# A change to a kernel

A Trainium2 kernel in raw Bass. Each change is traced through the code before it is run; then its result is given, and at the end why.

## The inputs

From the reference program:

~~~python
D_MODEL = 1024
BATCH = 1
SEQ = 256
DEPTH = 2
ATTN_HEAD_DIM = 64
ATTN_HEADS = D_MODEL // (2 * ATTN_HEAD_DIM)
ATTN_WIDTH = ATTN_HEADS * 2 * ATTN_HEAD_DIM
Q_BLOCK = 128
NUM_BUCKETS = 32
MAX_EXACT = NUM_BUCKETS // 2
MAX_DISTANCE = 128
SSD_D_INNER = 2 * D_MODEL
SSD_HEAD_DIM = 64
SSD_HEADS = SSD_D_INNER // SSD_HEAD_DIM
SSD_GROUPS = 4
SSD_D_STATE = 128
SSD_CONV = 4
SSD_CHUNK = 128
SSD_CONV_DIM = SSD_D_INNER + 2 * SSD_GROUPS * SSD_D_STATE
SSD_IN_DIM = 2 * SSD_D_INNER + 2 * SSD_GROUPS * SSD_D_STATE + SSD_HEADS
FFN_DIM = D_MODEL * 7 // 2
N_EXPERTS = 8
TOP_K = 2
NORM_EPS = 1e-6
kernel_name = "hybrid_diffattn_ssd_moe"
_drawn_inputs = setup_inputs
def setup_inputs(seed: int = 0) -> dict:
    key = jax.random.key(seed)
    ks = iter(jax.random.split(key, 40))
    n_even = (DEPTH + 1) // 2
    n_odd = DEPTH // 2
    def nrm(shape, scale):
        return jax.random.normal(next(ks), shape, jnp.float32) * scale
    def gain(shape):
        return 1.0 + nrm(shape, 0.02)
    dt0 = jnp.exp(jax.random.uniform(next(ks), (n_odd, SSD_HEADS), jnp.float32)
                  * (math.log(0.1) - math.log(0.001)) + math.log(0.001))
    dt_bias = dt0 + jnp.log(-jnp.expm1(-dt0))
    a_log = jnp.log(jax.random.uniform(next(ks), (n_odd, SSD_HEADS), jnp.float32, minval=1.0, maxval=16.0))
    return {
        "x": nrm((BATCH, SEQ, D_MODEL), 1.0),
        "rel_bias": nrm((NUM_BUCKETS, ATTN_HEADS), 0.5),
        "norm_mix": gain((DEPTH, D_MODEL)),
        "norm_ffn": gain((DEPTH, D_MODEL)),
        "attn_w_in": nrm((n_even, D_MODEL, 3 * ATTN_WIDTH), D_MODEL ** -0.5),
        "attn_q_gain": gain((n_even, ATTN_HEAD_DIM)),
        "attn_k_gain": gain((n_even, ATTN_HEAD_DIM)),
        "attn_lambda": nrm((n_even, 4, ATTN_HEAD_DIM), 0.1),
        "attn_subln": gain((n_even, 2 * ATTN_HEAD_DIM)),
        "attn_w_out": nrm((n_even, ATTN_WIDTH, D_MODEL), ATTN_WIDTH ** -0.5),
        "ffn_w_gate": nrm((n_even, D_MODEL, FFN_DIM), D_MODEL ** -0.5),
        "ffn_w_up": nrm((n_even, D_MODEL, FFN_DIM), D_MODEL ** -0.5),
        "ffn_w_down": nrm((n_even, FFN_DIM, D_MODEL), FFN_DIM ** -0.5),
        "ssd_w_in": nrm((n_odd, D_MODEL, SSD_IN_DIM), D_MODEL ** -0.5),
        "ssd_conv_w": nrm((n_odd, SSD_CONV, SSD_CONV_DIM), SSD_CONV ** -0.5),
        "ssd_conv_b": nrm((n_odd, SSD_CONV_DIM), 0.02),
        "ssd_dt_bias": dt_bias,
        "ssd_a_log": a_log,
        "ssd_d": gain((n_odd, SSD_HEADS)),
        "ssd_norm": gain((n_odd, SSD_D_INNER)),
        "ssd_w_out": nrm((n_odd, SSD_D_INNER, D_MODEL), SSD_D_INNER ** -0.5),
        "moe_router": nrm((n_odd, D_MODEL, N_EXPERTS), D_MODEL ** -0.5),
        "moe_w_gate": nrm((n_odd, N_EXPERTS, D_MODEL, FFN_DIM), D_MODEL ** -0.5),
        "moe_w_up": nrm((n_odd, N_EXPERTS, D_MODEL, FFN_DIM), D_MODEL ** -0.5),
        "moe_w_down": nrm((n_odd, N_EXPERTS, FFN_DIM, D_MODEL), FFN_DIM ** -0.5),
    }
def setup_inputs(seed=0):
    import zlib
    import numpy as np
    out = dict(_drawn_inputs(seed))
    spreads = {}
    factors = {}
    for name, (base, spread) in spreads.items():
        noise = np.random.default_rng([zlib.crc32(name.encode()), seed]).standard_normal(out[name].shape)
        drawn = base * np.exp(spread * noise) if base else spread * noise
        out[name] = __import__('jax').numpy.asarray(drawn.astype(out[name].dtype))
    for name, factor in factors.items():
        out[name] = (out[name] * factor).astype(out[name].dtype)
    return out
~~~

## The kernel

This version passes the check below. Parts that the changes do not touch are left out, as marked.

~~~python
import math
from contextlib import ExitStack
import numpy as np
import concourse.bass as bass
from concourse import mybir
F32 = mybir.dt.float32
F32R = mybir.dt.float32r
I32 = mybir.dt.int32
ALU = mybir.AluOpType
ACT = mybir.ActivationFunctionType
AX_X = mybir.AxisListType.X
P = 128
D = 1024
KD = D // P
T = 256
TT = T // P
# ... lines 17 to 25 left out
E = 8
SLOTS = 96
PASSES = 3
JOBS = E * PASSES
# ... lines 30 to 46 left out
NORM_MIX, NORM_FFN, CONV_B, SSD_NORM, SUBLN, Q_GAIN, K_GAIN = 0, 16, 32, 56, 72, 73, 74
# ... lines 48 to 86 left out
class Chain:
    def __init__(self, eng, sem):
        self.eng, self.sem, self.n = eng, sem, 0
    def link(self, ins):
        self.n += 1
        ins.then_inc(self.sem, 1)
        self.eng.wait_ge(self.sem, self.n)
# ... lines 94 to 98 left out
    def plan(self, name, bank, tile=None):
# ... lines 100 to 156 left out
def hybrid_trunk(nc, x, rel_bias, norm_mix, norm_ffn, attn_w_in, attn_q_gain, attn_k_gain, attn_lambda,
# ... lines 158 to 167 left out
    with ExitStack() as ctx:
        def sb(name, shape, dt=F32):
            return ctx.enter_context(nc.sbuf_tensor(name, shape, dt))
        def sem(name):
            return ctx.enter_context(nc.semaphore(name))
        cst = sb("cst", [P, NCONST])
        colA = sb("colA", [P, 96])
        colB = sb("colB", [P, 80])
# ... lines 176 to 197 left out
        hTg, ehidT = hTg_full[:, :, :, 0:SLOTS], ehidT_full[:, :, :, :, 0:SLOTS]
# ... lines 199 to 238 left out
        lg, oh, tw, rj, cj, lower, beats = carve(
# ... lines 240 to 244 left out
        next_weight, this_weight = small[0:SLOTS, 41:42], small[0:SLOTS, 42:43]
# ... lines 246 to 265 left out
        def C(name, n=P):
            a, b = CONSTS[name]
            return cst[0:n, a:b]
        bank = [ctx.enter_context(nc.psum_tensor(f"bank{b}", [P, 512], F32)) for b in range(8)]
# ... lines 270 to 337 left out
        for half in range(2):
# ... lines 339 to 399 left out
        token_rate, rate_ready = sem("token_rate"), sem("rate_ready")
# ... lines 401 to 413 left out
        top_diff, top_exp, sel_ready, flag_ready = (sem(n) for n in ("top_diff", "top_exp", "sel_ready", "flag_ready"))
        place_ready = sem("place_ready")
        list_ready, this_ready = sem("list_ready"), sem("this_ready")
        in_h_rows, in_hrow = sem("in_h_rows"), sem("in_hrow")
        summed = sem("summed")
        hg_hi = sem("hg_hi")
# ... lines 420 to 426 stand in the diff
            return w[512 * t:512 * (t + 1), :].rearrange("(k p) n -> p k n", p=P)
        W_IN = ssd_w_in[0]
        SOURCE = {
            "attn_q": lambda t: cols(attn_w_in[0], 512 * t), "attn_k": lambda t: cols(attn_w_in[0], D + 512 * t),
            "attn_v": lambda t: cols(attn_w_in[0], 2 * D + 512 * t), "attn_out": lambda t: rws(attn_w_out[0], t),
            "ffn_gate": lambda t: cols(ffn_w_gate[0], 512 * t), "ffn_up": lambda t: cols(ffn_w_up[0], 512 * t),
# ... lines 433 to 437 left out
        def view(kind, s):
            by_rows = kind.endswith("out") or kind.endswith("down")
            return slot_mem(s).rearrange("p (k n) -> p k n", k=4 if by_rows else KD)
# ... lines 441 to 453 left out
        def _(sp):
# ... lines 455 to 472 left out
            def job_tiles(e, job, first):
                for m, (kind, c) in enumerate(ET):
                    slot = EXPERT_SLOT[m % RING]
                    if not first or m >= RING:
# ... lines 477 to 489 left out
            with sp.If(more > 0):
                with sp.Fori(1, PASSES) as p:
                    with sp.Fori(0, E) as e:
                        job_tiles(e, p * E + e, False)
                sp.wait_ge(summed, 16 * (JOBS + 1))
                sp.wait_ge(in_hrow, 16 * JOBS)
# ... lines 496 to 499 left out
        def _(pool):
            for src, part, r0, c0 in (
                    (norm_ffn.rearrange("i (b p) -> (i b) p", p=P), 1, NORM_FFN, 0),
# ... lines 503 to 513 left out
            pool.dma_start(lam_in, attn_lambda.rearrange("o a d -> o (a d)").broadcast_to([P, 4 * HD])).then_inc(in_lam, 16)
# ... lines 515 to 522 left out
            pool.dma_start(alog[:, 0, :], ssd_a_log[0:1, :].broadcast_to([P, SH])).then_inc(in_dt, 16)
            pool.dma_start(alog[:, 1, :], ssd_dt_bias[0:1, :].broadcast_to([P, SH])).then_inc(in_dt, 16)
            pool.dma_start(router[:, :, :], moe_router[0].rearrange("(k p) n -> p k n", p=P)).then_inc(in_router, 16)
            pool.wait_ge(in_dt, 48)
            nc.gpsimd.tensor_tensor(wdt[:, :, :], wdt[:, :, :],
                                    colB[:, NORM_MIX + KD:NORM_MIX + 2 * KD].unsqueeze(2).broadcast_to([P, KD, SH]),
                                    ALU.mult).then_inc(wdt_ready, 1)
            pool.wait_ge(in_router, 16)
            nc.gpsimd.tensor_tensor(router[:, :, :], router[:, :, :],
                                    colB[:, NORM_FFN + KD:NORM_FFN + 2 * KD].unsqueeze(2).broadcast_to([P, KD, E]),
                                    ALU.mult).then_inc(router_ready, 1)
            for c in range(NC_F):
                for hf in range(2):
                    pool.wait_ge(gate_silu_done, 2 * c + hf + 1)
                    s_ = sg[:, 2 * (c % 2) + hf, :].rearrange("p (a t) -> p a t", a=2)
                    nc.gpsimd.tensor_tensor(s_, s_, rstd[:, 0:T].unsqueeze(1).broadcast_to([P, 2, T]),
                                            ALU.mult).then_inc(gate_scaled, 1)
            for i in range(8, 12):
                B.released(pool, ("conv", i))
                pool.wait_ge(conv_out, i - 1)
                for j in range(2):
                    blk = conv_block(i) + j
                    last = nc.gpsimd.tensor_scalar(cvb[:, i % 2, j * T:(j + 1) * T], xr[:, i % 4, j * T:(j + 1) * T],
                                                   colA[:, 72 + blk:73 + blk], colB[:, CONV_B + blk:CONV_B + blk + 1],
                                                   ALU.mult, ALU.add)
                last.then_inc(conv_first_late, 1)
            for i in XNAT_BANK:
                B.released(pool, ("xnat", i))
# ... lines 551 to 556 stand in the diff
            pool.wait_ge(summed, 16)
            def add_rows(job):
                pool.wait_ge(y_ready_e, 2 * (job + 2))
                if job:
                    pool.wait_ge(summed, 16 * (job + 1))
                pool.indirect_dma_start(out[0], bass.IndirectOffsetOnAxis(this_token, 0), ynat[0:SLOTS, :], None,
                                        compute_op=ALU.add).then_inc(summed, 16)
            def fetch_rows(job):
# ... lines 565 to 567 left out
                pool.indirect_dma_start(hrow[0:SLOTS, :], None, h_rows, bass.IndirectOffsetOnAxis(next_token, 0))\
                    .then_inc(in_hrow, 16)
            def jobs(first, end):
                for job in range(first, end):
# ... lines 572 to 577 left out
            with pool.If(more > 0):
                jobs(E, JOBS)
                add_rows(JOBS - 1)
# ... lines 581 to 583 left out
        def _(pe):
# ... lines 585 to 603 left out
            def turn_x(i):
                B.claim(pe, ("x", i))
                pe.wait_ge(in_x[i], 16)
                for j in range(2):
                    for tt in range(TT):
                        last = nc.tensor.transpose(bank[4 + i][:, j * T + tt * P:j * T + (tt + 1) * P],
                                                   xin[:, tt, (2 * i + j) * P:(2 * i + j + 1) * P], C("ident"))
                B.finish(last, ("x", i))
            def mean_of_sum(n):
# ... lines 613 to 616 left out
                last = mm(bank[b][:, 0:T], C("mean_d"), sqT[:, 0, :], True, True)
                for tt in range(0 if n else TT):
                    last = mm(bank[b][:, T + tt:T + tt + 1], sqT[:, 0, tt * P:(tt + 1) * P], C("mean_d")[:, 0:1],
                              True, True)
                B.finish(last, ("ms", n))
            def keep_busy(b, products, width=512, moving=cst):
                for _ in range(products):
                    mm(bank[b][:, 0:width], C("ident"), moving[:, 0:width], True, True)
            def project(tile, banks, q, fresh=None):
# ... lines 626 to 635 left out
                for j in range(2):
                    w = parts(tile, q, j)
                    k = 2 * q + j
                    for m in range(4):
                        last = three(bank[banks[m // 2]][:, (m % 2) * T:(m % 2 + 1) * T],
                                     [p[:, m * P:(m + 1) * P] for p in w], [h2[:, k, part, :] for part in range(2)],
                                     k == 0 and m % 2 == 0, k == KD - 1 and m % 2 == 1)
                last.then_inc(w_used, 1)
            def project_columns(tile, m):
# ... lines 645 to 649 left out
                for k in range(KD):
                    mm(o[:, :], w_h[:, k * P:(k + 1) * P], h2[:, k, :, :].rearrange("p a t -> p (a t)"), k == 0, False, True)
                for k in range(KD):
                    last = mm(o[:, 0:T], w_l[:, k * P:(k + 1) * P], h2[:, k, 0, :], False, k == KD - 1, True)
                last.then_inc(w_used, 1)
            def down(acc, tile, first, last_tile, between=None):
# ... lines 656 to 660 left out
                for q in range(4):
# ... lines 662 to 668 left out
                    for m in range(KD):
                        b = m // 2
                        if first and q == 0 and m % 2 == 0:
                            B.claim(pe, (acc, b))
                        last = three(bank[b][:, (m % 2) * T:(m % 2 + 1) * T], [p[:, m * P:(m + 1) * P] for p in w],
                                     [act[:, q, part, :] for part in range(2)],
                                     first and q == 0 and m % 2 == 0, last_tile and q == 3 and m % 2 == 1)
# ... lines 676 to 678 left out
            def attention(at):
                if at == ROWS_AT:
# ... lines 681 to 689 left out
                    B.finish(mm(bank[6][:, 0:16], C("odd_even", SH), small[0:SH, 0:16], True, True), "dcol")
# ... lines 691 to 693 left out
                if at in QK_MEAN_AT:
                    for hf in range(2):
# ... lines 696 to 698 left out
                        B.finish(mm(bank[B.at["qk_ms", i][0]][:, :], C("mean_hd"), sqb[:, hf, :], True, True), ("qk_ms", i))
# ... lines 700 to 901 left out
            def gather_first():
                pe.wait_ge(place_ready, 1)
# ... lines 904 to 918 left out
            def first_list():
                pe.wait_ge(table_ready, 1)
# ... lines 921 to 931 left out
            def job_body(job, first=False):
# ... lines 933 to 973 left out
                for c in range(NC_F):
# ... lines 975 to 978 left out
                    if c == 2:
                        job_claim(pe, "list", job)
                        pe.wait_ge(place_ready, job + 2)
# ... lines 982 to 1002 left out
        def _(act):
            chain = Chain(act, act_step)
            fn = nc.scalar.activation
# ... lines 1006 to 1020 left out
            def squares(n):
                for b in range(4):
                    B.released(act, (SUMMED[n], b))
                    fn(sqT[:, 2 * b:2 * b + 2, :], xT[:, 2 * b:2 * b + 2, :], ACT.Square).then_inc(sq_ready, 1)
            def token_rms(n, width):
# ... lines 1026 to 1030 left out
                fn(rstd[:, 0:width], rstd[:, 0:width], ACT.Exp, scale=-0.5).then_inc(rstd_ready, 1)
# ... lines 1032 to 1046 left out
            def copy_v(t):
                for tt in range(TT):
                    B.ready(act, ("v", 2 * t + tt))
                    act.wait_ge(rstd_ready, 1)
                    B.release(fn(V[:, tt, t * 512:(t + 1) * 512], bank[2 * t + tt][:, :], ACT.Identity,
                                 scale=rstd[:, T + tt:T + tt + 1]), ("v", 2 * t + tt))
            def attention(at):
                if at in SQUARES_AT:
                    for hf in range(2):
# ... lines 1056 to 1059 left out
                        fn(sqb[:, hf, :].rearrange("p (a t) -> p a t", a=2), qk_at(i), ACT.Square).then_inc(qk_sq, 1)
                if at in V_AT:
                    copy_v(V_AT[at])
                if at in QK_MEAN_AT:
                    for hf in range(2):
# ... lines 1065 to 1070 left out
                        fn(rq[:, hf, :], rq[:, hf, :], ACT.Exp, scale=-0.5).then_inc(qk_rstd, 1)
# ... lines 1072 to 1085 left out
                if at in VALUES_AT:
                    b = VALUES_AT[at]
                    B.ready(act, ("o", b))
                    fn(qT[:, 2 * b:2 * b + 2, :], bank[VALUES_BANK[b]][:, :], ACT.Square).then_inc(o_sq, 1)
# ... lines 1090 to 1094 left out
                if at in O_MEAN_AT:
# ... lines 1096 to 1099 left out
                    fn(qT[:, 2 * b:2 * b + 2, :], qT[:, 2 * b:2 * b + 2, :], ACT.Exp, scale=-0.5).then_inc(o_rstd, 1)
            def silu_gate(c):
                for hf in range(2):
# ... lines 1103 to 1106 left out
                    fn(sg[:, 2 * (c % 2) + hf, :], sg[:, 2 * (c % 2) + hf, :], ACT.Silu).then_inc(gate_silu_done, 1)
# ... lines 1108 to 1126 left out
            def conv_silu(k):
# ... lines 1128 to 1130 left out
                fn(dest[:, at:at + 2, :], cvb[:, k % 2, :], ACT.Silu).then_inc(conv_out, 1)
            def ssd_decays():
                act.wait_ge(in_dt, 48)
                fn(alog[:, 0, :], alog[:, 0, :], ACT.Exp).then_inc(a_exp, 1)
                act.wait_ge(sp_abs, 1)
                chain.link(fn(dta[:, :, :], dta[:, :, :], ACT.Exp, scale=-1.0))
                fn(dta[:, :, :], dta[:, :, :], ACT.Ln, bias=C("one")).then_inc(sp_ln, 1)
# ... lines 1138 to 1142 left out
            def core(g, half):
# ... lines 1144 to 1158 left out
                fn(o, o, ACT.Exp, scale=-1.0).then_inc(dec_ready, 1)
            def gate_silu(groups):
                for g in groups:
                    for hf in range(2):
                        B.released(act, ("z", g, hf))
                    fn(zr[:, 4 * g:4 * g + 4, :], zr[:, 4 * g:4 * g + 4, :], ACT.Silu).then_inc(z_silu, 1)
            def gated_squares(groups):
                for g in groups:
                    act.wait_ge(gated, g + 1)
                    fn(zr[:, 4 * g:4 * g + 4, :], xsT[:, 4 * g:4 * g + 4, :], ACT.Square).then_inc(y_sq, 1)
            def y_rms(g):
# ... lines 1170 to 1174 left out
                fn(rg[:, g % 2, :], rg[:, g % 2, :], ACT.Exp, scale=-0.5).then_inc(y_rstd, 1)
# ... lines 1176 to 1182 left out
            def constant_columns():
                for name, dest, src in (("rowsB", colB[:, 16:ROWS_B], bank[4][:, 16:ROWS_B]),
# ... lines 1185 to 1190 left out
            B.release(nc.scalar.copy(colB[:, 0:16], bank[2][:, 0:16]), "mix")
# ... lines 1192 to 1196 left out
            for n, (kind, t) in enumerate(DT):
# ... lines 1198 to 1222 left out
                if before == ("ssd_z", 1):
                    nc.scalar.preload_act_table(ACT.Silu)
# ... lines 1225 to 1249 left out
                if before == ("ssd_x", 3):
                    nc.scalar.preload_act_table(ACT.Silu)
# ... lines 1252 to 1256 left out
                if before == ("ssd_z", 3):
                    gated_squares([2])
                    nc.scalar.preload_act_table(ACT.Silu)
# ... lines 1260 to 1264 left out
                if before == ("ssd_z", 2):
                    y_hi(0)
                    nc.scalar.preload_act_table(ACT.Silu)
# ... lines 1268 to 1291 left out
                if n == 0:
                    token_rms(0, T + TT)
                    act.wait_ge(lam_dot, 2)
                    fn(small[:, 22:24], small[:, 20:22], ACT.Exp).then_inc(lam_exp, 1)
# ... lines 1296 to 1306 left out
            def router_turns():
# ... lines 1308 to 1310 left out
                for tt in range(TT):
                    B.released(act, ("xnat", 2 * tt))
                    B.released(act, ("xnat", 2 * tt + 1))
                    last = fn((esg[:, :, :].rearrange("p a n -> p (a n)"), ynat)[tt], xnat[:, tt, :], ACT.Square,
                              accum_out=squared[:, tt:tt + 1])
                chain.link(last)
                chain.link(fn(squared, squared, ACT.Ln, bias=C("eps"), scale=1.0 / D))
                fn(cj[:, :, JOBS + 1], squared, ACT.Exp, scale=-0.5).then_inc(token_rate, 1)
            def gathered_first():
                for half in range(2):
# ... lines 1321 to 1333 stand in the diff
                    nc.scalar.copy(hTg[:, 0, 4 * half:4 * half + 4, :],
                                   bank[1 + 2 * half][:, 0:4 * SLOTS].rearrange("p (k n) -> p k n", k=4))\
                        .then_inc(hg_hi, 1)
            def copy_result(job, halves=(0, 1)):
                act.wait_ge(w_used, job * 4 * NE + WQ)
                act.wait_ge(this_ready, job + 1)
                act.wait_ge(rows_ready, 4)
                for half in halves:
                    fn(ynat[0:SLOTS, half * 512:(half + 1) * 512], bank[4 + half][0:SLOTS, :], ACT.Identity,
                       scale=this_weight).then_inc(y_ready_e, 1)
            def job_body(job, first=False):
                def split(tile):
                    w = expert_landed(act, tile, job)
                    for q in range(4):
                        if tile == ET[0] and q == 1 and not first:
# ... lines 1349 to 1351 left out
                        if first and tile == ("gate", 1) and q == 2:
# ... lines 1353 to 1357 left out
                def silu_gate(c):
# ... lines 1359 to 1361 left out
                    fn(esg[0:SLOTS, c % 2, :], bank[c % 2][0:SLOTS, :], ACT.Silu, scale=this_rate)\
                        .then_inc(free[c % 2], 1)
                def hidden_hi(c):
                    job_ready(act, ("hidT", c), job)
                    nc.scalar.copy(ehidT[:, c % 2, 0, :, :], bank[6][:, 0:4 * SLOTS].rearrange("p (k n) -> p k n", k=4)).then_inc(hid_hi, 1)
                for tile in ET:
                    kind, c = tile
                    split(tile)
                    if kind == "up":
                        if c:
                            hidden_hi(c - 1)
                        if c or not first:
                            silu_gate(c)
# ... lines 1375 to 1382 stand in the diff
            job_body(0, True)
            with act.Fori(1, E) as job:
                job_body(job)
            act.wait_ge(flag_ready, 1)
            more = act.value_load(flag[0:1, 0:1], min_val=0, max_val=1)
            with act.If(more > 0):
                with act.Fori(E, JOBS) as job:
                    job_body(job)
            copy_result(more * (JOBS - E) + E, (0,))
        @block.vector
        def _(dve):
            chain = Chain(dve, dve_step)
            link = chain.link
            V_ = nc.vector
            tt_, ts_, stt = V_.tensor_tensor, V_.tensor_scalar, V_.scalar_tensor_tensor
            V_.memset(sqT.rearrange("p k t -> p (k t)")[:, 0:512], 1.0).then_inc(ones_set, 1)
            def bias_and_skip_tables():
                dve.wait_ge(in_const, 16)
                dve.wait_ge(in_misc, 16 * N_MISC)
                V_.memset(relb[BUCKETS:BUCKETS + 1, :], MASKED).then_inc(relb_set, 1)
                V_.memset(router_wide[:, :, E:SH], 0.0).then_inc(router_zero, 1)
                V_.memset(spread_mem[2 * SH:P, :].bitcast(F32), 0.0).then_inc(spread_zero, 1)
                ts_(small[0:SH, 0:16], C("pair_of", SH), small[0:SH, 16:17], None, ALU.mult).then_inc(relb_set, 1)
            def lam_products():
                dve.wait_ge(in_lam, 16)
                for j in range(2):
                    V_.tensor_tensor_reduce(lam_in[:, 2 * j * HD:(2 * j + 1) * HD], lam_in[:, 2 * j * HD:(2 * j + 1) * HD],
                                            lam_in[:, (2 * j + 1) * HD:(2 * j + 2) * HD], 1.0, 0.0, ALU.mult, ALU.add,
                                            small[:, 20 + j:21 + j]).then_inc(lam_dot, 1)
                B.released(dve, "rowsB")
                link(ts_(small[:, 25:26], colB[:, Q_GAIN:Q_GAIN + 1], HD ** -0.5, None, ALU.mult))
                link(ts_(small[:, 26:27], colB[:, SUBLN:SUBLN + 1], 1.0 - LAMBDA_INIT, None, ALU.mult))
            def per_token(out, src):
                return tt_(out, src, rstd[:, 0:T].unsqueeze(1).broadcast_to([P, 2, T]), ALU.mult)
# ... lines 1417 to 1420 left out
            def residual(acc, b):
                B.ready(dve, (acc, b))
                B.release(tt_(xT[:, 2 * b:2 * b + 2, :], xT[:, 2 * b:2 * b + 2, :],
                              bank[b][:, :].rearrange("p (a t) -> p a t", a=2), ALU.add), (acc, b))
            GAIN_AT = (NORM_MIX, NORM_FFN, NORM_MIX + KD)
            LAST_READER = (None, ("attn_out", 1), ("ffn_down", NC_F - 1))
            def raw_lo(n, b):
# ... lines 1428 to 1430 left out
                for k in (2 * b, 2 * b + 1):
                    src = xT[:, k, :] if n else bank[4 + b][:, (k % 2) * T:(k % 2 + 1) * T]
                    last = stt(out=h2[:, k, 1, :], in0=src, scalar=colB[:, GAIN_AT[n] + k:GAIN_AT[n] + k + 1],
                               in1=h2[:, k, 0, :].bitcast(F32), op0=ALU.mult, op1=ALU.subtract)
                last.then_inc(h_lo, 1)
            def take_x(i):
                B.release(V_.tensor_copy(xT[:, 2 * i:2 * i + 2, :], bank[4 + i][:, :]), ("x", i))
            def sum_squares(n):
                dve.wait_ge(sq_ready, 4 * n + 4)
                for half in (4, 2, 1):
                    last = tt_(sqT[:, 0:half, :], sqT[:, 0:half, :], sqT[:, half:2 * half, :], ALU.add)
                    if half > 1:
                        link(last)
# ... lines 1444 to 1457 left out
            def input_lo(tile, src):
                place, i = row_input(tile)
                dve.wait_ge(in_hi, i + 1)
                tt_(place[:, :, 1, :], src, place[:, :, 0, :].bitcast(F32), ALU.subtract).then_inc(in_lo, 1)
            def lam():
                dve.wait_ge(lam_exp, 1)
                link(tt_(small[:, 24:25], small[:, 23:24], small[:, 22:23], ALU.subtract))
                ts_(small[:, 24:25], small[:, 24:25], -LAMBDA_INIT, None, ALU.add).then_inc(lam_ready, 1)
            def scores(at):
                if at in SCORES_AT:
# ... lines 1468 to 1474 left out
                    for m in range(2):
                        B.ready(dve, ("s", h, m))
                        for qb in range(2):
                            a, n = qb * P, P + qb * P
                            j = 2 * m + qb
                            last = V_.tensor_tensor_reduce(L[:, h % 2, m * 384 + a:m * 384 + a + n],
                                                           bank[4 + m][:, a:a + n], bias[:, h, T - n:T], 1.0, -3e38,
                                                           ALU.add, ALU.max, s[:, j:j + 1])
# ... lines 1483 to 1485 left out
                    ts_(s[:, 4:8], s[:, 0:4], -1.0, None, ALU.mult).then_inc(logit_ready, 1)
            def scale_values(b):
# ... lines 1488 to 1490 left out
                B.release(stt(out=oT[:, pair, :], in0=bank[VALUES_BANK[b]][:, :].rearrange("p (a t) -> p a t", a=2),
                              scalar=small[:, 26:27], in1=qT[:, pair, :], op0=ALU.mult, op1=ALU.mult), ("o", b))
                B.released(dve, ("o", b))
                V_.tensor_copy(small[:, 31:32], small[:, 24:25]).then_inc(o_ready, 1)
            def attention(at):
                if at in O_SCALE_AT and O_SCALE_AT[at] == 0:
                    scale_values(0)
                if at in WEIGHTS_AT:
# ... lines 1499 to 1503 left out
                    link(V_.reciprocal(s[:, 8:12], s[:, 8:12]))
                    link(ts_(s[:, 12:14], s[:, 10:12], small[:, 24:25], None, ALU.mult))
                    for qb in range(2):
                        a, n = qb * P, P + qb * P
                        last = ts_(A[:, h % 2, a:a + n], L[:, h % 2, a:a + n], s[:, 8 + qb:9 + qb], None, ALU.mult)
                    link(last)
                    for qb in range(2):
                        a, n = qb * P, P + qb * P
                        last = stt(out=A[:, h % 2, a:a + n], in0=L[:, h % 2, 384 + a:384 + a + n],
                                   scalar=s[:, 12 + qb:13 + qb], in1=A[:, h % 2, a:a + n], op0=ALU.mult,
                                   op1=ALU.add)
                    last.then_inc(attn_ready, 1)
                if at in RAW_SCALE_AT:
                    t = RAW_SCALE_AT[at]
                    dve.wait_ge(rstd_ready, 1)
                    for hf in range(2):
# ... lines 1520 to 1523 left out
                        rate = rstd[:, 0:T].unsqueeze(1).broadcast_to([P, 2, T])
                        if t % 2 == 0:
                            src, rate = (v.rearrange("p a (b t) -> p a b t", b=TT) for v in (src, rate))
                        B.release(tt_(out, src, rate, ALU.mult), ("qk", i))
# ... lines 1528 to 1535 left out
                if at in O_SCALE_AT:
# ... lines 1537 to 1541 left out
                    place = in2[b - b % 2][:, 2 * (b % 2):2 * (b % 2) + 2, :, :]
                    tt_(place[:, :, 1, :], oT[:, pair, :], place[:, :, 0, :].bitcast(F32), ALU.subtract).then_inc(o_lo, 1)
# ... lines 1544 to 1643 left out
            def core(g, half):
# ... lines 1645 to 1647 left out
                tt_(o, o, cbm[:, g % 2, :].unsqueeze(1).broadcast_to([P, 4, T + P]), ALU.mult).then_inc(m_ready, 1)
# ... lines 1649 to 1668 left out
            def sum_gated(groups):
                for g in groups:
                    dve.wait_ge(y_sq, g + 1)
                    link(tt_(zr[:, 4 * g:4 * g + 2, :], zr[:, 4 * g:4 * g + 2, :], zr[:, 4 * g + 2:4 * g + 4, :], ALU.add))
                    tt_(zr[:, 4 * g, :], zr[:, 4 * g, :], zr[:, 4 * g + 1, :], ALU.add).then_inc(y_sum, 1)
# ... lines 1674 to 1830 left out
            def per_expert(v):
                return v.rearrange("p (t e) -> p t e", e=E)
            order = C("rank_of")
            tt_(lower, order.unsqueeze(1).broadcast_to([P, E, E]), order.unsqueeze(2).broadcast_to([P, E, E]), ALU.is_gt)
            B.ready(dve, "logits")
            B.release(V_.tensor_copy(folded[:, :], bank[4][:, 0:T]), "logits")
            lg_ = lg[:, :, :]
            B.ready(dve, "logit_sum")
            B.release(V_.tensor_copy(lg_, bank[4][:, 0:TT * E].rearrange("p (t e) -> p t e", e=E)), "logit_sum")
            B.released(dve, "logit_sum")
            tmp = per_expert(tw[:, 2, :])
            oh1, oh2, sel, comb = (per_expert(oh[:, j, :]) for j in range(4))
            m1, m2 = tw[:, 3, 0:TT], tw[:, 4, 0:TT]
            better, equal = beats[:, :, 0, :], beats[:, :, 1, :]
            each = lg_.unsqueeze(2).broadcast_to([P, TT, E, E])
            other = lg_.unsqueeze(3).broadcast_to([P, TT, E, E])
            better, equal = (v.rearrange("p (t e) f -> p t e f", t=TT) for v in (better, equal))
            link(tt_(equal, each, other, ALU.is_equal))
            tt_(better, each, other, ALU.is_gt)
            link(tt_(equal, equal, lower.unsqueeze(1).broadcast_to([P, TT, E, E]), ALU.mult))
            above = oh[:, 3, :]
            link(V_.tensor_reduce(above, beats.rearrange("p n a f -> p n (a f)"), AX_X, ALU.add))
            ts_(oh[:, 2, :], above, 2.0, None, ALU.is_lt).then_inc(sel_ready, 1)
            dve.wait_ge(sel_ready, 1)
            token = C("token").unsqueeze(2).broadcast_to([P, TT, E])
            sign, rest, rest_token, at = (per_expert(tw[:, j, :]) for j in (11, 2, 5, 6))
            ts_(sign, sel, 2.0, -1.0, ALU.mult, ALU.add)
            ts_(rest, sel, -1.0, 1.0, ALU.mult, ALU.add)
            ts_(oh[:, 0, :], above, 1.0, None, ALU.is_lt)
            link(V_.tensor_reduce(m1, lg_, AX_X, ALU.max))
            lg2 = per_expert(tw[:, 7, :])
            tt_(rest_token, rest, token, ALU.mult)
            tt_(oh2, sel, oh1, ALU.subtract)
            link(stt(out=lg2, in0=oh1, scalar=-3e38, in1=lg_, op0=ALU.mult, op1=ALU.add))
            link(V_.tensor_reduce(m2, lg2, AX_X, ALU.max))
            link(tt_(tw[:, 0, 0:TT], m2, m1, ALU.subtract))
# ... lines 1867 to 1869 left out
            link(tt_(rest, bank[2][:, 2 * E:3 * E].unsqueeze(1).broadcast_to([P, TT, E]), rest, ALU.mult))
            link(tt_(at, at, rest, ALU.add))
            place = rj[:, :, 0:E]
            link(tt_(place, at, rest_token, ALU.add))
            def places(job):
                for tt in range(TT):
                    last = ts_(Pm[:, tt, :], C("slot_no"), rj[:, tt, bass.ds(job, 1)], None, ALU.is_equal)
                last.then_inc(place_ready, 1)
            def pass_places():
                link(V_.tensor_reduce(tw[:, 0, E:E + 1], bank[2][:, 2 * E:3 * E], AX_X, ALU.max))
# ... lines 1880 to 1920 stand in the diff
                    last.then_inc(free[b], 1)
            def first_list():
                B.ready(dve, "list0")
                V_.tensor_copy(this_rate, bank[7][0:SLOTS, JOBS + 1:JOBS + 2]).then_inc(rate_ready, 1)
                V_.tensor_copy(next_token, bank[7][0:SLOTS, 0:1])
                B.release(V_.tensor_copy(next_weight, bank[7][0:SLOTS, 1:2]), "list0")
                B.released(dve, "list0")
                V_.tensor_copy(small[:, 31:32], small[:, 24:25]).then_inc(list_ready, 1)
            def take_rate(job):
                dve.wait_ge(list_ready, job + 1)
                V_.tensor_copy(this_rate, next_rate).then_inc(rate_ready, 1)
# ... lines 1932 to 1938 stand in the diff
                        ALU.subtract).then_inc(free[b], 1)
            def take_list(job):
                dve.wait_ge(summed, job * 16 + 16)
                dve.wait_ge(list_ready, job + 1)
                V_.tensor_copy(this_token, next_token)
                V_.tensor_copy(this_weight, next_weight).then_inc(this_ready, 1)
            def next_list(job):
                job_ready(dve, "list", job)
                dve.wait_ge(this_ready, job + 2)
                dve.wait_ge(rate_ready, job + 1)
                V_.tensor_copy(next_rate, bank[7][0:SLOTS, JOBS + 1:JOBS + 2])
                V_.tensor_copy(next_token, bank[7][0:SLOTS, 0:1])
                V_.tensor_copy(next_weight, bank[7][0:SLOTS, bass.ds(job + 2, 1)]).then_inc(free[7], 1)
                job_released(dve, "list", job)
                V_.tensor_copy(small[:, 31:32], small[:, 24:25]).then_inc(list_ready, 1)
            def job_body(job, first=False):
                def split(tile):
                    w = expert_landed(dve, tile, job)
# ... lines 1957 to 1966 stand in the diff
                        dve.wait_ge(w_hi, job * 4 * NE + (WQ + n + 1))
                        hi, lo = (wsplit[:, EXPERT_BUFFER[n % SPLITS], part, :].rearrange("p (k n) -> p k n", n=w.shape[2])
                                  for part in range(2))
                        tt_(lo, quarter(w, q), hi.bitcast(F32), ALU.subtract).then_inc(w_lo, 1)
                def hidden(c):
                    job_released(dve, ("g", c), job)
                    tile_finished(dve, ("up", c), job)
                    if c:
                        job_ready(dve, ("hidT", c - 1), job)
                    tt_(ehid[0:SLOTS, :], esg[0:SLOTS, c % 2, :], bank[2 + c % 2][0:SLOTS, :], ALU.mult)\
                        .then_inc(hid_ready, 1)
                def hidden_lo(c):
                    dve.wait_ge(hid_hi, job * NC_F + (c + 1))
                    tt_(ehidT[:, c % 2, 1, :, :], bank[6][:, 0:4 * SLOTS].rearrange("p (k n) -> p k n", k=4),
# ... lines 1981 to 1987 left out
                ROWS_BEHIND = {("up", 2): 0, ("down", 1): 1, ("gate", 3): 2, ("up", 3): 3}
                for tile in ET:
                    kind, c = tile
                    if first and tile == ET[0]:
                        continue
                    split(tile)
                    if first and tile in ROWS_BEHIND:
                        rows_times_gain(ROWS_BEHIND[tile])
                    if first and tile == ("up", 0):
                        first_list()
                    if tile == ET[0]:
                        take_rate(job)
                    if kind == "up" and c:
# ... lines 2001 to 2006 stand in the diff
                    if tile == ("gate", 1):
                        hidden(0)
                    elif kind == "down" and c < NC_F - 1:
                        hidden(c + 1)
            places(0)
# ... lines 2012 to 2021 stand in the diff
            more = dve.value_load(flag[0:1, 0:1], min_val=0, max_val=1)
            with dve.If(more > 0):
                with dve.Fori(E, JOBS) as job:
                    job_body(job)
            last = more * (JOBS - E) + E
            dve.wait_ge(w_used, last * 4 * NE + WQ)
            ts_(ynat[0:SLOTS, 512:1024], bank[5][0:SLOTS, :], this_weight, None, ALU.mult).then_inc(y_ready_e, 1)
# ... lines 2029 to 2045 left out
~~~

## The check

Each version is built for the chip and then run in the instruction-level simulator with its race detector on. The run must end, and the outputs must be finite and agree with the reference within bounds. A version can fail by a data race, a semaphore race, a deadlock, NaN or inf, wrong values, a read of memory that it has not written, or a refusal by the build. The simulator fills memory that was never written with NaN and refuses most reads of bytes that still belong to an earlier tile.

## Change 1, to the kernel above

~~~diff
--- before.py
+++ after.py
@@ -420,7 +420,7 @@
         hid_hi = sem("hid_hi")
         hid_ready = sem("hid_ready")
         y_ready_e = sem("y_ready_e")
-        table_ready = sem("table_ready")
+        table_ready, pool_step = sem("table_ready"), sem("pool_step")
         def cols(w, c0):
             return w[:, c0:c0 + 512].rearrange("(k p) n -> p k n", p=P)
         def rws(w, t):
@@ -551,6 +551,32 @@
             pool.dma_start(out[0].rearrange("(a p) n -> p a n", p=P), xnat[:, :, :]).then_inc(summed, 16)
             pool.wait_ge(token_rate, 1)
             pool.dma_start(gain_row, norm_ffn[1:2, :].broadcast_to([P, D])).then_inc(in_gain_row, 16)
+            pool_link = Chain(pool, pool_step).link
+            G_ = nc.gpsimd
+            oh1, oh2, comb = (oh[:, j, :].rearrange("p (t e) -> p t e", e=E) for j in (0, 1, 3))
+            tmp, under = (tw[:, j, :].rearrange("p (t e) -> p t e", e=E) for j in (2, 7))
+            difference, ratio, w1, w2, den = (tw[:, j, 0:TT] for j in (0, 1, 8, 9, 10))
+            rate, place = cj[:, :, JOBS + 1], rj[:, :, 0:E]
+            pool.wait_ge(place_ready, 1)
+            G_.tensor_tensor(difference, difference, rate, ALU.mult).then_inc(top_diff, 1)
+            for p in range(1, PASSES):
+                later = rj[:, :, p * E:(p + 1) * E]
+                pool_link(G_.tensor_scalar(under, place, float(p * SLOTS), float(T), ALU.is_lt, ALU.mult))
+                pool_link(G_.tensor_scalar(later, place, -float(p * SLOTS), None, ALU.add))
+                pool_link(G_.tensor_tensor(later, later, under, ALU.add))
+            G_.memset(rj[:, :, JOBS:JOBS + 1], -1.0)
+            pool.wait_ge(top_exp, 1)
+            pool_link(G_.tensor_scalar(den, ratio, 1.0, None, ALU.add))
+            pool_link(G_.tensor_tensor(w1, rate, den, ALU.divide))
+            pool_link(G_.tensor_tensor(w2, w1, ratio, ALU.mult))
+            G_.tensor_tensor(comb, oh1, w1.unsqueeze(2).broadcast_to([P, TT, E]), ALU.mult)
+            pool_link(G_.tensor_tensor(tmp, oh2, w2.unsqueeze(2).broadcast_to([P, TT, E]), ALU.mult))
+            pool_link(G_.tensor_tensor(comb, comb, tmp, ALU.add))
+            G_.tensor_copy(cj[:, :, 1:1 + E], comb)
+            for p in range(1, PASSES):
+                pool_link(G_.tensor_scalar(under, place, float(p * SLOTS), None, ALU.is_ge))
+                pool_link(G_.tensor_tensor(cj[:, :, 1 + p * E:1 + (p + 1) * E], comb, under, ALU.mult))
+            G_.tensor_copy(cj[:, :, 0:1], C("token").unsqueeze(2)).then_inc(table_ready, 1)
             pool.wait_ge(rows_ready, 4)
             pool.dma_start(h_rows.rearrange("(a p) n -> p a n", p=P), xnat[:, :, :]).then_inc(in_h_rows, 16)
             pool.wait_ge(in_h_rows, 16)
@@ -1321,13 +1347,11 @@
                     gather_ready(act, half, 0)
                     for q in range(4):
                         d = 4 * half + q
-                        last = fn(hTg[:, 0, d, :], bank[1 + 2 * half][:, q * SLOTS:(q + 1) * SLOTS], ACT.Identity,
-                                  scale=colB[:, NORM_FFN + KD + d:NORM_FFN + KD + d + 1])
-                    last.then_inc(hg_hi, 1)
+                        fn(hTg[:, 0, d, :], bank[1 + 2 * half][:, q * SLOTS:(q + 1) * SLOTS], ACT.Identity,
+                           scale=colB[:, NORM_FFN + KD + d:NORM_FFN + KD + d + 1]).then_inc(hg_hi, 1)
             def second_weight():
                 act.wait_ge(top_diff, 1)
                 fn(tw[:, 1, 0:TT], tw[:, 0, 0:TT], ACT.Exp).then_inc(top_exp, 1)
-                nc.scalar.preload_act_table(ACT.Silu)
             def gathered(job):
                 for half in range(2):
                     gather_ready(act, half, job)
@@ -1375,8 +1399,9 @@
                     if tile == ("gate", 0):
                         if first:
                             router_turns()
+                            second_weight()
                             gathered_first()
-                            second_weight()
+                            nc.scalar.preload_act_table(ACT.Silu)
                             nc.scalar.copy(small[:, 32:33], small[:, 24:25]).then_inc(y_ready_e, 2)
                         else:
                             copy_result(job)
@@ -1880,41 +1905,13 @@
                 B.release(ts_(flag[:, 0:1], tw[:, 0, E:E + 1], float(SLOTS), None, ALU.is_gt), "rank")
                 B.released(dve, "rank")
                 V_.tensor_copy(flag[:, 1:2], flag[:, 0:1]).then_inc(flag_ready, 1)
-            rate = cj[:, :, JOBS + 1]
-            under = per_expert(tw[:, 7, :])
-            w1, w2, den = tw[:, 8, 0:TT], tw[:, 9, 0:TT], tw[:, 10, 0:TT]
-            def rated_difference():
-                dve.wait_ge(token_rate, 1)
-                tt_(tw[:, 0, 0:TT], tw[:, 0, 0:TT], rate, ALU.mult).then_inc(top_diff, 1)
-            def later_places():
-                for p in range(1, PASSES):
-                    later = rj[:, :, p * E:(p + 1) * E]
-                    link(ts_(under, place, float(p * SLOTS), float(T), ALU.is_lt, ALU.mult))
-                    link(stt(out=later, in0=place, scalar=-float(p * SLOTS), in1=under, op0=ALU.add, op1=ALU.add))
-                V_.memset(rj[:, :, JOBS:JOBS + 1], -1.0)
-            def two_weights():
-                dve.wait_ge(top_exp, 1)
-                link(ts_(den, tw[:, 1, 0:TT], 1.0, None, ALU.add))
-                link(V_.reciprocal(w1, den))
-                link(tt_(w1, w1, rate, ALU.mult))
-                link(tt_(w2, w1, tw[:, 1, 0:TT], ALU.mult))
-            def combined_weights():
-                tt_(comb, oh1, w1.unsqueeze(2).broadcast_to([P, TT, E]), ALU.mult)
-                link(tt_(tmp, oh2, w2.unsqueeze(2).broadcast_to([P, TT, E]), ALU.mult))
-                link(tt_(comb, comb, tmp, ALU.add))
-                V_.tensor_copy(cj[:, :, 1:1 + E], comb)
-                for p in range(1, PASSES):
-                    link(ts_(under, place, float(p * SLOTS), None, ALU.is_ge))
-                    link(tt_(cj[:, :, 1 + p * E:1 + (p + 1) * E], comb, under, ALU.mult))
-                V_.memset(this_weight, 0.0).then_inc(this_ready, 1)
-                V_.tensor_copy(cj[:, :, 0:1], C("token").unsqueeze(2)).then_inc(table_ready, 1)
             def gathered_first():
                 for half in range(2):
                     gather_ready(dve, half, 0)
-                    dve.wait_ge(hg_hi, half + 1)
                     b = 1 + 2 * half
                     for q in range(4):
                         d = 4 * half + q
+                        dve.wait_ge(hg_hi, d + 1)
                         last = stt(out=hTg[:, 1, d, :], in0=bank[b][:, q * SLOTS:(q + 1) * SLOTS],
                                    scalar=colB[:, NORM_FFN + KD + d:NORM_FFN + KD + d + 1],
                                    in1=hTg[:, 0, d, :].bitcast(F32), op0=ALU.mult, op1=ALU.subtract)
@@ -1932,7 +1929,7 @@
             def gathered(job):
                 for half in range(2):
                     gather_ready(dve, half, job)
-                    dve.wait_ge(hg_hi, job * 2 + (half + 1))
+                    dve.wait_ge(hg_hi, job * 2 + (6 + half + 1))
                     b = 1 + 2 * half
                     o = hTg[:, :, 4 * half:4 * half + 4, :]
                     tt_(o[:, 1], bank[b][:, 0:4 * SLOTS].rearrange("p (k n) -> p k n", k=4), o[:, 0].bitcast(F32),
@@ -1957,10 +1954,8 @@
                     for q in range(4):
                         if tile == ET[0] and q == 1:
                             gathered(job)
-                        if first and tile == ("up", 0) and q == 1:
-                            two_weights()
                         if first and tile == ("up", 0) and q == 2:
-                            combined_weights()
+                            V_.memset(this_weight, 0.0).then_inc(this_ready, 1)
                         if tile == ET[-1] and q == 2:
                             hidden_lo(NC_F - 1)
                         n = 4 * EXPERT[tile] + q
@@ -2001,6 +1996,7 @@
                         hidden_lo(c - 1)
                     if tile == ("up", 1):
                         take_list(job)
+                        dve.wait_ge(table_ready, 1)
                         places(job + 1)
                     if tile == ("up", 3):
                         next_list(job)
@@ -2012,10 +2008,8 @@
             pass_places()
             first_lo(1)
             first_lo(2)
-            rated_difference()
             gathered_first()
             first_lo(3)
-            later_places()
             job_body(0, True)
             with dve.Fori(1, E) as job:
                 job_body(job)
~~~

### Trace

1. The hunks in order.
 - `pool_step`: one new semaphore.
 - Pool gains the weight table: `tw` rows 0, 1, 2, 7, 8, 9, 10, `oh` rows 0, 1, 3, `rj`, `cj`, with `place_ready`, `top_diff`, `top_exp`, `table_ready`.
 - ACT `gathered_first`: `hg_hi` now rises once per q (8 in total, was 2), over banks 1 and 3.
 - `second_weight` moves ahead of `gathered_first`, and the Silu preload goes after it.
 - DVE loses `rated_difference`, `later_places`, `two_weights` and `combined_weights`.
 - DVE `gathered_first` waits `hg_hi >= d + 1` per q.
 - DVE `gathered` waits `job * 2 + (6 + half + 1)`.
 - The memset of `this_weight` stands alone at ("up", 0), q 2.
 - `dve.wait_ge(table_ready, 1)` comes before `places(job + 1)`.

2. Are Pool's inputs complete? `difference` is `tw[:, 0, 0:2]`, written by the linked `tt_(tw[:, 0, 0:TT], m2, m1, ...)`. `place` is written by a linked add before `places(0)`, whose last instruction raises `place_ready` to 1. `oh1` and `oh2` are older still. `rate` is `cj[:, :, 25]`, written by ACT's Exp that raises `token_rate`, and Pool waits for that just above. `C("token")` was already read by DVE before `place_ready`. Every input is covered.

3. Does DVE collide with Pool's writes after `place_ready`? `pass_places` writes `tw[:, 0, 8:9]`, while Pool writes `tw[:, 0, 0:2]`: disjoint bytes. `places(0)` reads `rj` column 0. Pool writes columns 8..15, 16..23 and 24, and only reads 0..7. `rest` (row 2), `lg2` (row 7) and `above` (`oh` row 3) have their last printed DVE readers before `place_ready`. No overlap remains.

4. Pool chain by hand. For p=1, `under = (place < 96) * 256` is linked, `later = place - 96` is linked, and `later += under` is linked. For p=2 the same runs with 192, and `under` is rewritten only after the earlier add completed. The old code computed (place - 96p) + under, the same value.
 - After `top_exp`, `den = ratio + 1`, `w1 = rate / den` (was reciprocal times rate, equal within rounding), and `w2 = w1 * ratio`, each linked.
 - The first `comb` write has no link, but the next instruction has one, before `comb` is read.
 - Does an increment on a later Pool instruction cover earlier unlinked ones (`memset` of `rj`, copy into `cj`)? The Trainium skill's GPSIMD page has each core take instructions in order and completion require all eight cores with writes drained. The final copy's `table_ready` therefore covers them. Elementwise work stays in each core's own 16 partitions, so stale cross-core reads do not arise.

5. Legality on Pool. `tw`, `oh`, `rj` and `cj` come from `carve`; its lines are left out, but DVE accesses to them never name a bank, and `cj` is separate from `bank[7]`. No printed Pool operand is PSUM. Whether Pool accepts `ALU.divide`, `is_lt` and `is_ge` the Trainium skill does not say. The total semaphore count cannot be formed either; only one is added.

6. Could the new waits form a cycle? ACT runs `router_turns` (token_rate 1), then waits for `top_diff`. Pool raises it after `token_rate` and `place_ready`. `place_ready` comes from DVE before any `gathered_first`. ACT then raises `top_exp`, and Pool finishes the table. PE's `first_list` needs `table_ready`, which no longer depends on DVE's split of ("up", 0). Pool's later `rows_ready` wait stands after `table_ready`. The printed lines give no cycle.

7. Which waits left with the DVE blocks? `token_rate`: ACT's Square reads `xnat`, which `rows_times_gain` may rewrite. DVE still waits `hg_hi >= 1`, raised by ACT after `chain.link(last)` of those Squares, so that order survives. `top_exp`: its DVE consumers are gone. `later_places` gave DVE its own `rj` columns; `places(job + 1)` reads them with `job + 1` up to 24. The new `table_ready` wait stands before `places(1)`, and so before all of these reads.

8. `this_ready`: the memset gives 1 at job 0; `take_list(0)` gives 2 later on the same queue. `copy_result(1)` waits for 2. `next_list(0)` waits for `this_ready >= 2`. Counts hold.

9. `hg_hi` counts. Job 0 now gives 1..8. Job 1 gives 9 and 10, and DVE waits 2+6+1 = 9 and 10. Job 23 waits 53 and 54; ACT has given 8 + 2*23 = 54 by then. The PE lines that might also wait for `hg_hi` are left out. `free[b]`, raised by DVE after all four q, is the other signal printed.

10. Who touches banks 1 and 3 at the same time? ACT, half 0: for each q, `fn(hTg[:, 0, d, :], bank[1 + 2 * half][:, q * SLOTS:(q + 1) * SLOTS], ...)` with `.then_inc(hg_hi, 1)`. DVE, half 0: for each q, `dve.wait_ge(hg_hi, d + 1)`, then `stt(... in0=bank[b][:, q * SLOTS:...])` with the same bank.
 - Trip q=0: ACT reads bank 1 columns 0..95, giving `hg_hi` 1. ACT goes straight on to q=1, reading columns 96..191. DVE is released at 1 and reads columns 0..95.
 - These two reads have no wait between them: ACT waits for nothing from DVE inside the half.
 - Same bank, all 128 partitions, therefore the same quadrants. 4*96*4 = 1536 bytes lie within the 2 KiB bank, so q does not change the bank.

11. Is read against read harmless? The values in SBUF are fine: DVE's `hTg[:, 0, d, :]` is complete at count d+1. The PSUM side differs. The Trainium skill's PSUM page states that ScalarE and VectorE reads of one bank and quadrant at once raise `PSUM_COLLISION`, even on disjoint columns, and that the readers get wrong data.
 - The old wait `hg_hi >= half + 1`, with the increment only on the fourth instruction, kept DVE off bank 1 until ACT had left for bank 3.
 - Middle trip, half 1: after 5, DVE reads bank 3 columns 0..95 while ACT reads 96..191. Same conflict.
 - Last trip, d=7: ACT has finished, so no conflict there.
 - Could DVE always be late? It reaches this after `first_lo(2)`, and ACT now waits for Pool's `top_diff` before the first read, which makes it likelier that DVE is already waiting. Nothing orders them on any schedule.

12. Later-job `gathered` keeps one ACT instruction per half and DVE waits for it, so banks 1 and 3 are serialized there.

13. Weighing: the Pool table, its counts and its moved waits close on printed lines, apart from the unsettled ALU ops on Pool. The fault met is the unordered ACT and DVE access to bank 1 in `gathered_first`, repeated on bank 3. The forecast is a PSUM bank conflict; the remaining doubt is whether the race detector counts two reads.

Verdict before the run: it fails with a data race (chance of passing: 42 in 100).

### Result

The version was refused by the build.

~~~text
AssertionError: tensor_tensor on nc.gpsimd: divide with in0 dt.float32, in1 dt.float32 and out dt.float32 has no Pool-engine datapath: with a floating-point out the Pool engine runs only pow, or add, subtract and mult on floating-point inputs (neuron-cc: NCC_IBIR766 "the Pool engine only supports pow/add/subtract/mult for float TensorTensor", or NCC_IXCG966 / NCC_IXCG083 when in0 is a 32- or 64-bit integer); use nc.vector.tensor_tensor
  line 2037, in kernel: hybrid_trunk(nc, *args)
  line 499, in hybrid_trunk: @block.gpsimd
  line 570, in _: pool_link(G_.tensor_tensor(w1, rate, den, ALU.divide))
~~~

## Trying a fix

Step 5 left open whether Pool accepts `ALU.divide`; the message answers it. A Pool `tensor_tensor` with floating-point output runs only pow, add, subtract and mult. The added line `pool_link(G_.tensor_tensor(w1, rate, den, ALU.divide))` has three dt.float32 operands, so it is refused when the instruction is created, before any simulation. It replaced DVE's reciprocal followed by a multiply. The other printed Pool `tensor_tensor` calls use add or mult; the `is_lt` calls, in `tensor_scalar`, come earlier and were accepted. A repair that stays on Pool has to form rate / den from the allowed operations. den to the power -1, times rate, does so. Column `JOBS` of `rj` is already set to -1.0 by Pool, ahead of the linked write of `den`, so it serves as the exponent; a return to DVE would need another handshake.

~~~diff
--- before.py
+++ after.py
@@ -568,5 +568,6 @@
             pool.wait_ge(top_exp, 1)
             pool_link(G_.tensor_scalar(den, ratio, 1.0, None, ALU.add))
-            pool_link(G_.tensor_tensor(w1, rate, den, ALU.divide))
+            pool_link(G_.tensor_tensor(w1, den, rj[:, :, JOBS], ALU.pow))
+            pool_link(G_.tensor_tensor(w1, w1, rate, ALU.mult))
             pool_link(G_.tensor_tensor(w2, w1, ratio, ALU.mult))
             G_.tensor_tensor(comb, oh1, w1.unsqueeze(2).broadcast_to([P, TT, E]), ALU.mult)
~~~

Both replacements use operations that the message allows, and each is linked before its result is read. `den` is above 1, so the power is finite. `pool_step` gains one count, which `Chain` tracks itself. Left open are `is_ge` in Pool's later `tensor_scalar`, likely accepted as `is_lt` was, the dtype of `rj`, likely float32, and the unordered reads of banks 1 and 3 by ACT and DVE from steps 10 and 11, which this patch leaves and the run may now report. Chance of passing: 66 in 100.

The patched version failed with a data race.

~~~text
PsumBankConflict: PSUM bank conflict (core 0): DVE READ(bank1) and the earlier Activation READ(bank1) both use PSUM bank 1, partitions 0-31, and nothing orders them: the earlier instruction is Activation instruction #469 and engine DVE is only synchronized with Activation instructions through #466. Two engines may not access one 2048-byte PSUM bank within the same 32-partition quadrant at the same time, reads included and whether or not their bytes overlap (here partitions 0-127 on Activation and 0-127 on DVE): the bank is one single-ported RAM per partition and the hardware does not arbitrate. On trn2 the NEFF runs to completion and NRT reports TRAINIUM_NC_ERROR_TYPE_PSUM_COLLISION (NRT_EXEC_COMPLETED_WITH_ERR, code 1004), a colliding read can return corrupted data and a colliding Activation or DVE write is mostly dropped; measured for every pairing of a PE write, an Activation read or write and a DVE read or write in one block, clean across quadrants and across banks. Order the two with a semaphore wait, or put them on different banks. (neuron-cc's scheduler fences such pairs, in a
~~~

### A second try, on top of the first

The first fault is gone: the version built and ran, so pow was accepted, and the conflict of steps 10 and 11, which the refusal hid, now shows. In `gathered_first` ACT raises `hg_hi` after each q. DVE is synchronized through Activation #466 while Activation #469 also reads bank 1, three instructions on, which fits q = 0 and q = 3. Both cover partitions 0-127. DVE's `hg_hi >= d + 1` orders the `hTg` values but not the shared bank. The message ends cut, inside its remark on neuron-cc. Bank 3 has the same slip at counts 5 to 7. DVE must wait for all four ACT reads of a half: counts 4 and 8, or 4 * half + 4. Changing DVE's wait leaves ACT's eight increments and the later `6 + half + 1` offset intact.

~~~diff
--- before.py
+++ after.py
@@ -1913,5 +1913,5 @@
                     for q in range(4):
                         d = 4 * half + q
-                        dve.wait_ge(hg_hi, d + 1)
+                        dve.wait_ge(hg_hi, 4 * half + 4)
                         last = stt(out=hTg[:, 1, d, :], in0=bank[b][:, q * SLOTS:(q + 1) * SLOTS],
                                    scalar=colB[:, NORM_FFN + KD + d:NORM_FFN + KD + d + 1],
~~~

At count 4 ACT has finished with bank 1 and goes on to bank 3; at 8 it has finished with bank 3. ACT waits for nothing from DVE between the four reads of a half, so no printed line makes a cycle. Job 1 still waits for 9 and 10. Increments past 4 follow the counted ones on ACT, so the count is safe. The risk left is a later fault in the Pool table that this stop may have hidden. Chance of passing: 82 in 100.

The patched version passed the check.

The run confirms that the build accepts pow and that the per-half wait orders the reads of banks 1 and 3; the patched version was not run on a chip. The pair of patches cures both faults. The Pool table stays on Pool. The second patch gives up DVE following ACT q by q inside a half. ACT's eight increments remain, though this DVE loop uses only counts 4 and 8.

## Why change 1 failed

The build's operator set for a floating-point Pool `tensor_tensor` decides the refusal. Before the change DVE formed the quotient with a reciprocal and a multiply, so no divide reached Pool.

Behind it stood the PSUM bank rule that step 11 states: two engines' reads of one bank and quadrant need an order. The old `hg_hi` increment after the fourth read, with a per-half wait, supplied it.

On a chip. The build refuses this version, so no program exists and nothing reaches a chip.

The trace in hindsight. Step 5 met the right question, whether Pool accepts `ALU.divide`, but step 13 set it apart as unsettled and then wrongly named the race detector's count of two reads as the remaining doubt. Step 5 also put a `tensor_tensor` divide together with `tensor_scalar` comparisons, though the builder treats them differently: it accepted the comparisons. Step 4 checked only the arithmetic of `w1 = rate / den`. The printed code held a hint, not proof: the kept Pool `tensor_tensor` calls use `ALU.mult`, and the removed DVE code used a reciprocal and a multiply. Knowing Pool's float operator set settles it.

Steps 10 and 11 were right about a second fault, which the refusal hid from the first run. The run after the first patch reported it on bank 1, which also answers step 13's doubt: the check does count two reads. The verdict named the kind of the second fault, not of the one that the build met first.

To carry over. When arithmetic moves from DVE to Pool, check each operator together with its instruction form and dtype against what Pool runs; a `tensor_tensor` there with a floating-point output takes only pow, or add, subtract and mult on floating-point inputs. A build refusal of this kind comes before any race, so an unsettled operand rule should be settled before a suspected race is given as the verdict. A count that makes SBUF values ready does not by itself order the producer's later accesses to a PSUM bank and quadrant against the other engine's accesses there, reads included.
